# A change to a kernel

A Trainium2 kernel in raw Bass. Each change is traced through the code before it is run; then its result is given, and at the end why.

## The inputs

From the reference program:

~~~python
D_MODEL = 1024
BATCH = 1
SEQ = 256
DEPTH = 2
N_META = 16
N_A_LAYERS = DEPTH // 2
N_B_LAYERS = DEPTH - N_A_LAYERS
POOL_WINDOWS = (2, 4, 8, 16)
N_POOL_GROUPS = len(POOL_WINDOWS)
POOL_GROUP_DIM = D_MODEL // N_POOL_GROUPS
HEAD_DIM = 64
N_Q_HEADS = D_MODEL // HEAD_DIM
N_KV_HEADS = max(1, N_Q_HEADS // 8)
GROUP = N_Q_HEADS // N_KV_HEADS
ATTN_DIM = N_Q_HEADS * HEAD_DIM
KV_DIM = N_KV_HEADS * HEAD_DIM
WINDOW = 128
BLOCK = 128
N_BUCKETS = 32
MAX_DISTANCE = 128
D_FF = (((8 * D_MODEL + 2) // 3 + 255) // 256) * 256
EPS = 1e-6
PAD_FRONT = (-N_META) % BLOCK
DEPTH_2 = 1
CHUNK = 64
P_DIM = 256
SB_HEAD_DIM = 64
SB_WIDTH = 3 * D_MODEL // 8
SB_HEADS = SB_WIDTH // SB_HEAD_DIM
SB_QBLOCK = 128
ML_HEADS = 4
ML_WIDTH = 3 * D_MODEL // 8
ML_HEAD_DIM = ML_WIDTH // ML_HEADS
CONV_K = 4
SGU_WIDTH = D_MODEL - SB_WIDTH - ML_WIDTH
SGU_GROUPS = 4
SGU_GROUP_DIM = SGU_WIDTH // SGU_GROUPS
SGU_BLOCK = 128
N_GROUPS = 4
EXPERTS_PER_GROUP = 8
TOP_K = 2
MOE_BLOCK = 512
def setup_inputs(seed=0):
    out = dict(first_inputs(seed))
    for name, value in second_inputs(seed + 1).items():
        if name != "x":
            out[name + "_2"] = value
    return out
def setup_inputs(seed=0):
    import zlib
    import numpy as np
    out = dict(_drawn_inputs(seed))
    spreads = {}
    factors = {'b_k': 8.0,
     'b_q': 3.921,
     'sinks': 8.0,
     'conv_b_2': 8.0,
     'igate_b_2': 64.0,
     'mnorm_g_2': 5.521,
     'sb_out_g_2': 3.532,
     'sgu_ln_g_2': 4.418,
     'sgu_ln_b_2': 21.963,
     'sgu_b_2': 5.511,
     'sgu_out_g_2': 4.475,
     'norm2_g_2': 2.727,
     'router_gb_2': 5.296,
     'router_eb_2': 8.0,
     'ple_norm_g_2': 64.0}
    for name, (base, spread) in spreads.items():
        noise = np.random.default_rng([zlib.crc32(name.encode()), seed]).standard_normal(out[name].shape)
        drawn = base * np.exp(spread * noise) if base else spread * noise
        out[name] = __import__('jax').numpy.asarray(drawn.astype(out[name].dtype))
    for name, factor in factors.items():
        out[name] = (out[name] * factor).astype(out[name].dtype)
    return out
~~~

## The kernel

This version passes the check below. Parts that the changes do not touch are left out, as marked.

~~~python
import numpy as np
import concourse.bass as bass
from concourse import mybir
from contextlib import ExitStack
F32 = mybir.dt.float32
F32R = mybir.dt.float32r
BF16 = mybir.dt.bfloat16
I32 = mybir.dt.int32
ACT = mybir.ActivationFunctionType
ALU = mybir.AluOpType
AX = mybir.AxisListType
P = 128
D = 1024
KD = D // P
N_META = 16
SEQ = 256
T = N_META + SEQ
NB = SEQ // P
# ... lines 19 to 23 left out
HD = 64
HEADS_PER_GROUP = 4
EPS = 1e-6
NEG = -1e30
SB_H = 6
SB_W = SB_H * HD
SB_C = SB_W // P
ML_H = 4
ML_D = 96
# ... lines 33 to 38 left out
FEW = 64
# ... lines 40 to 52 left out
FIRST = {}
_t = 0
for _name, _n, _ in STREAM:
    FIRST[_name] = _t
    _t += _n
SPLIT = [(_name, _p) for _name, _n, _ in STREAM if _name != "w_pool" for _p in range(2 * _n)]
SPLIT.insert(SPLIT.index(("w_q", 2)), ("w_kv", 0))
NUMBER = {_piece: _i for _i, _piece in enumerate(SPLIT)}
FIRST_PIECE = {_name: NUMBER[_name, 0] for _name, _ in SPLIT}
TRANSFERS = {"w_q": 4, "w_o": 4}
MORE, _more = {}, [0] * SLOTS
for _name, _n, _ in STREAM:
# ... lines 65 to 70 left out
NORMS = [("mixpre0", 8), ("mixpost0", 8), ("ffnpre0", 8), ("ffnpost0", 8), ("pre1", 8),
         ("mixpost1", 8), ("ffnpre1", 8), ("ffnpost1", 8), ("norm1", 8), ("sb_out", SB_C),
         ("norm2", 8), ("ple", 8), ("final", 8)]
NORM, SQ0 = {}, {}
_s = 0
for _i, (_name, _n) in enumerate(NORMS):
    NORM[_name], SQ0[_name] = _i, _s
    _s += _n
SUMMED = {"mixpost0": 4, "ffnpre0": 6, "ffnpost0": 7, "pre1": 6, "mixpost1": 7, "ffnpre1": 6, "ffnpost1": 7,
# ... lines 80 to 118 left out
def bass_two_blocks(nc, a, out):
    bias_rows = nc.dram_tensor("bias_rows", (NH, 3 * P), F32, kind="Internal").ap()
    ctx = ExitStack()
    with ctx:
# ... lines 123 to 125 left out
        def sem(name):
            if name not in sems:
                sems[name] = ctx.enter_context(nc.semaphore(name))
            return sems[name]
# ... lines 130 to 145 left out
        hs = sb("hs", [P, KD, T])
        mix = sb("mix", [P, KD, T])
# ... lines 148 to 156 left out
        ones = sb("ones", [P, P])
# ... lines 158 to 162 left out
        with ExitStack() as turn:
            xh = sb("xh", [P, 9, SEQ], F32R, turn)
            xl = sb("xl", [P, 9, SEQ], F32R, turn)
# ... lines 166 to 191 left out
        ps = ctx.enter_context(nc.psum_tensor("ps", [P, 8, 512], F32))
# ... lines 193 to 228 left out
        ob = take(ML_H, SEQ)
# ... lines 230 to 232 left out
        e1 = take(2, 3 * P)
        sp = take(2, 3 * P)
        aw = take(2, 3 * P)
        yaT = take(SB_C, SEQ)
        yb = take(ML_H, SEQ)
# ... lines 238 to 259 left out
        def V(name, i=0, rows=P):
            return vec[0:rows, VCOL[name] + i:VCOL[name] + i + 1]
        def R(name, n, at=0):
# ... lines 263 to 268 left out
        def ring_steps(eng, name, body, first=0, last=None):
# ... lines 270 to 302 left out
        def wait_hs(eng, k, c):
            eng.wait_ge(hs_add(c), k * (KD // 2) + c // 2 + 1)
# ... lines 305 to 319 left out
        def split_buffer(name, i, j):
            p = i * 2 + j if type(i) is int else 4 + j
            k = BUFFER[name, p]
            if k >= 2:
                high, low = third if k == 2 else fourth
                return high[:, :], low[:, :]
            return wh[:, k, :], wl[:, k, :]
# ... lines 327 to 354 left out
        def _(sp_):
            sp_.dma_start(hs[:, :, :], a["hT"]).then_inc(sem("hs_loaded"), 16)
# ... lines 357 to 429 left out
            sp_.wait_ge(sem("y_split"), 9)
            sp_.dma_start(wproj, a["w_proj"].rearrange("a p n -> p (a n)")).then_inc(sem("proj_loaded"), 16)
            for slot, i in ((0, 1), (1, 2), (2, 2), (3, 3)):
                done, count = tile_done("w_out", i)
                sp_.wait_ge(sem(done), count)
                experts(slot // CHUNKS, slot % CHUNKS)
            sp_.wait_ge(sem("wout_psum"), KD)
# ... lines 437 to 441 left out
            for i, count in ((0, (TEAMS - 2) * CHUNKS + 1), (1, (TEAMS - 1) * CHUNKS)):
                sp_.wait_ge(sem("chunk_used"), count)
                slot, _ = tile_at(FIRST["w_ple"] + i)
                sp_.dma_start(ring[:, slot, 0:4096], a["w_ple"][i:i + 1, :, :].rearrange("a p n -> p (a n)"))\
                   .then_inc(sem(f"tile_ready{slot}"), 16)
            for c in range(KD):
                sp_.wait_ge(sem("out_ready"), c + 1)
                sp_.dma_start(out[:, c, :], mix[:, c, 0:SEQ]).then_inc(sem("out_stored"), 16)
# ... lines 450 to 469 left out
        def residual_add(eng, k, cols, c):
            n = cols.stop - cols.start
            eng.wait_ge(sem("delta_ready"), k * KD + c + 1)
            eng.tensor_tensor(hs[:, c, cols], hs[:, c, cols], mix[:, c, 0:n], ALU.add).then_inc(hs_add(c), 1)
# ... lines 474 to 523 left out
        def _(pool):
            chain = Chain(pool, "pool_chain")
            pool.memset(ones[:, :], 1.0).then_inc(sem("ones_ready"), 1)
# ... lines 527 to 531 left out
            first = 2 * P
# ... lines 533 to 555 left out
            for s in range(2):
                pool.memset(zpre[s][0:ML_D, :, 0:3], 0.0).then_inc(sem("zpre_padded"), 1)
# ... lines 558 to 568 left out
            pool.wait_ge(sem("y_split"), 9)
# ... lines 570 to 579 left out
        def r_of(name):
            return rstd[:, NORM[name] % 2, :]
        def square(act, name, c, src, n, rows=P, **kw):
# ... lines 583 to 589 left out
            act.activation(square_at(name, c)[0:rows, 0:n], src, ACT.Square, **kw).then_inc(sem("sq_ready"), 1)
        def rsqrt(act, chain, name, width, n):
            r = r_of(name)[:, 0:n]
            act.wait_ge(sem("sq_used"), SQ0[name] + dict(NORMS)[name])
            chain(act.activation(r, ps[:, 6, 0:n], ACT.Ln, scale=1.0 / width, bias=EPS))
            act.activation(r, r, ACT.Exp, scale=-0.5).then_inc(sem("r_ready"), 1)
# ... lines 596 to 601 left out
        def split_hi(act, name, slot, rnd, i, j, size):
# ... lines 603 to 605 left out
            high, _ = split_buffer(name, i, j)
            for to, src in parts_of(name, high, ring[:, slot, j * size:(j + 1) * size], size):
                ins = act.activation(to, src, ACT.Copy)
            ins.then_inc(sem("hi_done"), 1)
        def split_lo(dve, name, slot, rnd, i, j, size):
            piece = NUMBER[name, i * 2 + j] if type(i) is int else i * 2 + (FIRST_PIECE[name] + j)
            dve.wait_ge(sem("hi_done"), piece + 1)
            high, low = split_buffer(name, i, j)
            w = ring[:, slot, j * size:(j + 1) * size]
            for (to, src), (h, _) in zip(parts_of(name, low, w, size), parts_of(name, high, w, size)):
                ins = dve.tensor_tensor(to, src, h.bitcast(F32), ALU.subtract)
            ins.then_inc(sem("lo_done"), 1)
        def kv_hi(act):
            act.wait_ge(sem("kv_loaded"), 6 * 16)
            buffer_free(act, "w_kv", 0, 0)
            act.activation(split_buffer("w_kv", 0, 0)[0], wkv, ACT.Copy).then_inc(sem("hi_done"), 1)
        def kv_lo(dve):
            dve.wait_ge(sem("hi_done"), NUMBER["w_kv", 0] + 1)
# ... lines 624 to 629 stand in the diff
            slot, rnd = tile_at(FIRST[name] + i)
            return [(slot, rnd, i, j, size) for j in range(2)]
        HEAD_PAIRS = NH // 2
        def keys_of(t):
            return (0, N_META + P) if t < 2 else (N_META, 2 * P)
        BY_HEAD = (0, 2, 1, 3)
        def score_bank(t):
            return ps[:, t % 2, t // 2 * SEQ:(t // 2 + 1) * SEQ]
        def weights_of(u, t):
            return lg[u % 4 // 2][:, u % 2 * 4 + t, :]
        def wo_out(act, c):
            act.wait_ge(sem("wo_psum"), c + 1)
            act.activation(mix[:, c, 0:SEQ], wo_bank(c), ACT.Identity, bias=V("b_o", c))\
               .then_inc(sem("mix_ready"), 1)
            square(act, "mixpost1", c, wo_bank(c), SEQ, bias=V("b_o", c))
        def conv_sigmoid(i):
            at = 4 + i % 2 * 2
            return mix[0:ML_D, at:at + 2, 0:SEQ]
        def sb_out_bank(c):
            return ps[:, 5 + c % 2 * 2, 0:SEQ]
        def y_chunks():
            return [(yaT[:, c, :], P) for c in range(SB_C)] + [(ycT[:, c, :], P) for c in range(NB)] \
                + [(yb[0:ML_D, h, :], ML_D) for h in range(ML_H)]
        def z_parts(parts, n):
            bank = ps[:, n % Z_BANKS, :]
            kind, i = parts
            if kind == "conv":
                return [(zpre[i // ML_H][0:ML_D, i % ML_H, 3:], bank[0:ML_D, 0:SEQ], ACT.Copy, {})]
            if kind == "ob":
                return [(ob[0:ML_D, i, :], bank[0:ML_D, 0:SEQ], ACT.Copy, {})]
            if kind == "gate":
                return [(gt[0:ML_H, i, :], bank[0:ML_H, 0:SEQ], ACT.Identity,
                         {"bias": V("fgate_b" if i else "igate_b", 0, ML_H)})]
            if kind == "qa":
                return [(qaT[:, i, :], bank[:, 0:SEQ], ACT.Copy, {"scale": HD ** -0.5})]
# ... lines 665 to 675 left out
        def ffn_act(act, chain, l, n, cols):
            gu, dn, pre, post = f"w_gu{l}", f"w_dn{l}", f"ffnpre{l}", f"ffnpost{l}"
            x = xhT if l == 0 else xh
            for c in range(KD):
                wait_hs(act, 2 * l, c)
                act.activation(x[:, c, 0:n], hs[:, c, cols], ACT.Copy, scale=V(pre, c)).then_inc(sem("xh_ready"), 1)
# ... lines 682 to 685 left out
            def silu(f, j):
                act.wait_ge(sem("gr_ready"), f + (l * NF + 1))
                act.activation(mix[:, 2 + j, 0:n], mix[:, j, 0:n], ACT.Silu).then_inc(sem("silu_ready"), 1)
# ... lines 689 to 700 left out
            def leave(c):
                act.wait_ge(sem("dn_psum"), 2 * (l * KD + c) + 2)
                act.activation(mix[:, c, 0:n], ps[:, 4 + c % 2, 0:n], ACT.Copy).then_inc(sem("mix_ready"), 1)
# ... lines 704 to 715 left out
        def _(act):
# ... lines 717 to 735 left out
            for c in range(KD):
                wait_hs(act, 1, c)
                act.activation(xh[:, c, :], hs[:, c, N_META:], ACT.Copy, scale=V("mixpre1", c)).then_inc(sem("xh_ready"), 1)
                square(act, "pre1", c, hs[:, c, :], T)
            kv_hi(act)
            for c in range(KD):
                act.activation(xkh[:, c, :], hs[:, c, :], ACT.Copy, scale=V("kv_norm", c)).then_inc(sem("xkh_ready"), 1)
# ... lines 743 to 790 left out
            for c in range(KD):
                act.wait_ge(sem("xn_ready"), c + 1)
                act.activation(xh[:, c, :], mix[:, c, 0:SEQ], ACT.Copy).then_inc(sem("xh_ready"), 1)
            products = iter(enumerate(x for outs in Z_OUT for x in outs))
            def leave(results):
                for parts in results:
                    n, _ = next(products)
# ... lines 798 to 801 left out
            def sgu_spread():
                act.wait_ge(sem("sgu_centred"), 1)
                act.activation(mix[:, 0:2, 0:SG_W], vc, ACT.Square).then_inc(sem("sgu_sq"), 1)
                act.wait_ge(sem("sgu_var"), 1)
                chain(act.activation(small[:, 8:16], small[:, 8:16], ACT.Ln, scale=1.0 / SG_D, bias=EPS))
                act.activation(small[:, 8:16], small[:, 8:16], ACT.Exp, scale=-0.5).then_inc(sem("sgu_r"), 1)
            def sgu_norm():
# ... lines 809 to 814 left out
                act.activation(small[:, 16:18], small[:, 16:18], ACT.Exp, scale=-0.5).then_inc(sem("sgu_yr"), 1)
            def sb_step(i):
                if i < SB_H:
# ... lines 818 to 823 left out
                    act.activation(e, e, ACT.Ln, bias=1.0).then_inc(sem("sb_ln"), 1)
                if 1 <= i <= SB_H:
# ... lines 826 to 828 left out
                    act.activation(aw[:, (i - 1) % 2, :], ps[:, 3 + (i - 1) % 2, 0:3 * P], ACT.Exp).then_inc(sem("sb_exp"), 1)
                if i >= 3 and i % 2 == 1:
# ... lines 831 to 833 left out
                    square(act, "sb_out", c, sb_out_bank(c), SEQ)
            def sigmoid(v):
                chain(act.activation(v, v, ACT.Exp, scale=-1.0))
                chain(act.activation(v, v, ACT.Ln, bias=1.0))
                return act.activation(v, v, ACT.Exp, scale=-1.0)
            for piece in range(14):
                leave(Z_OUT[piece][:-2])
                if piece < 12:
                    split_hi(act, "w_z", *halves("w_z", piece // 2 + 1, PIECE)[piece % 2])
                leave(Z_OUT[piece][-2:])
                if piece == 1:
                    act.preload_act_table_set("natural_log_exp_and_others")
                if piece == 3:
                    sgu_spread()
                if piece == 6:
                    sgu_norm()
                if piece == 9:
                    act.wait_ge(sem("yc_psum"), 1)
                    act.activation(ycT.rearrange("p a b -> p (a b)"), ps[:, 7, :], ACT.Copy).then_inc(sem("yc_ready"), 1)
                if piece >= SB_FIRST:
                    sb_step(piece - SB_FIRST)
                if piece == 8:
                    chain(act.activation(gt[0:ML_H, 2, :], gt[0:ML_H, 1, :], ACT.Abs))
                    chain(act.activation(gt[0:ML_H, 2, :], gt[0:ML_H, 2, :], ACT.Exp, scale=-1.0))
                    act.activation(gt[0:ML_H, 2, :], gt[0:ML_H, 2, :], ACT.Ln, bias=1.0).then_inc(sem("gate_ln"), 1)
                if piece == 10:
                    act.wait_ge(sem("gate_m"), 1)
                    act.activation(gt[0:ML_H, 6, :], gt[0:ML_H, 6, :], ACT.Exp, scale=-1.0).then_inc(sem("em_ready"), 1)
                if piece >= 10:
                    i = piece - 10
                    act.wait_ge(sem("conv_bounded"), i + 1)
                    sigmoid(conv_sigmoid(i)).then_inc(sem("conv_sig"), 1)
            rsqrt(act, chain, "sb_out", SB_W, SEQ)
            act.wait_ge(sem("ob_bounded"), 1)
# ... lines 868 to 878 stand in the diff
                if h >= 2:
                    act.wait_ge(sem("ml_num"), h - 1)
                for b, cols in ((0, slice(0, SEQ)), (1, slice(SEQ, 3 * P))):
                    act.activation(aw[:, h % 2, cols], sp[:, h % 2, cols], ACT.Exp, scale=-1.0,
# ... lines 883 to 889 stand in the diff
                if SB_C <= j < SB_C + NB:
                    act.wait_ge(sem("yc_ready"), 1)
                else:
                    act.wait_ge(sem("y_fin"), j + 1 if j < SB_C else j + 1 - NB)
                act.activation(xh[0:rows, j, :], src, ACT.Copy).then_inc(sem("yh_ready"), 1)
            ml_decay(0)
            ml_floor(0)
            ml_decay(1)
            ml_floor(1)
# ... lines 899 to 911 stand in the diff
                ml_square(h)
                y_high(SB_C + NB + h - 2)
                ml_rsqrt(h)
            for h in (2, 3):
                y_high(SB_C + NB + h)
            for i in range(1, 4):
                for x in halves("w_out", i, 9 * P):
                    split_hi(act, "w_out", *x)
            for c in range(KD):
                wait_hs(act, 4, c)
                square(act, "norm2", c, hs[:, c, N_META:], SEQ)
# ... lines 923 to 935 left out
            def gathered(n):
                act.wait_ge(sem("gathered"), 2 * n + 1)
                first = n % 2 * 4
                act.activation(xb[n // 2 % 2][:, first:first + 2, :].rearrange("p a n -> p (a n)"), ps[:, 5, :], ACT.Copy)\
                   .then_inc(sem("xb_ready"), 1)
            def extra(b):
                count = busiest(act, b)
                with act.If(count > FEW):
                    with act.Fori(0, ROUNDS - 1) as r:
                        over = Over(act, r, b)
                        over.wait("pe", "low gathered")
# ... lines 947 to 978 left out
            for c in range(KD):
                wait_hs(act, 5, c)
                act.activation(xh[:, c, :], hs[:, c, N_META:], ACT.Copy, scale=V("ple", c)).then_inc(sem("xh_ready"), 1)
# ... lines 982 to 986 left out
            for c in range(KD):
                act.wait_ge(sem("ple_scaled"), c + 1)
                act.activation(mix[:, c, 0:SEQ], mix[:, c, 0:SEQ], ACT.Sigmoid).then_inc(sem("ple_sig"), 1)
# ... lines 990 to 1002 left out
        def stay_busy(pe, bank, n):
            weights, moving = cst[:, 0:P // 2].bitcast(BF16), cst[:, 0:SEQ].bitcast(BF16)
            for _ in range(n):
                pe.matmul(ps[:, bank, :], weights, moving, start=True, stop=True)
        def ffn_pe(pe, mm3, sum_squares, l, n):
# ... lines 1008 to 1010 left out
            def piece(i, j):
                f = i * 2 + j
                pe.wait_ge(sem("lo_done"), f + (base + 1))
# ... lines 1014 to 1036 left out
            pe.wait_ge(sem("lo_done"), base + 2)
# ... lines 1038 to 1051 left out
            for c in range(KD):
                if c >= 2:
                    pe.wait_ge(sem("sq_ready"), SQ0[post] + c - 1)
                for j in range(2):
                    pe.wait_ge(sem("lo_done"), base + 2 * c + j + 1)
# ... lines 1057 to 1069 left out
        def _(pe):
            mm = pe.matmul
            def sum_squares(name, c, n, rows=P):
                k, last, summed = SQ0[name] + c, dict(NORMS)[name] - 1, SUMMED.get(name, 0)
                if c < summed - 1:
                    return
                first = c == max(summed - 1, 0)
                if first and NORM[name]:
                    pe.wait_ge(sem("r_ready"), NORM[name])
# ... lines 1079 to 1085 left out
                mm(ps[:, 6, 0:n], ones[0:rows, :], src, start=first, stop=(c == last)).then_inc(sem("sq_used"), summed if c < summed else 1)
            def mm3(o, w, x, first, last, swap=False):
                (wh_, wl_), (xh_, xl_) = w, x
                for n, (p, q) in enumerate(((wh_, xh_), (wl_, xh_), (wh_, xl_))):
                    if swap:
                        p, q = q, p
                    ins = mm(o, p, q, start=first and n == 0, stop=last and n == 2)
                return ins
# ... lines 1094 to 1098 left out
            mm(ps[0:NH, 7, 0:P], relb[:, :], C("buckets", rows=32), start=True, stop=True).then_inc(sem("brow_psum"), 1)
# ... lines 1100 to 1118 left out
            pe.wait_ge(sem("lo_done"), FIRST_PIECE["w_q"] + 2)
# ... lines 1120 to 1133 left out
            pe.wait_ge(sem("lo_done"), NUMBER["w_kv", 0] + 1)
# ... lines 1135 to 1140 left out
            def query(c):
                pe.wait_ge(sem("lo_done"), NUMBER["w_q", c // 2] + 1)
# ... lines 1143 to 1152 left out
            def scores(u):
                if u >= 4:
                    pe.wait_ge(sem("q_ready"), u + 1)
                for j in range(2):
                    rows = slice(j * HD, j * HD + HD)
                    if u:
                        pe.wait_ge(sem("lg_ready"), 4 * (u - 1) + 2 * j + 2)
                    for t in (j, 2 + j):
                        first, n = keys_of(t)
# ... lines 1162 to 1186 left out
            def project(c, k):
                if k == 0:
                    pe.wait_ge(sem("lo_done"), NUMBER["w_o", c // 2] + 1)
                pe.wait_ge(sem("o_ready"), k + 1)
                first = (k % 2 * 4 + k // 2) * 256 + c % 2 * P
# ... lines 1192 to 1250 left out
            def sb_scores(h):
                rows = slice(h % 2 * HD, h % 2 * HD + HD)
                pe.wait_ge(sem("z_evac"), z_done("ka", SB_C - 1))
# ... lines 1254 to 1266 left out
            def sb_values(h):
# ... lines 1268 to 1271 left out
                if h == 4:
                    pe.wait_ge(sem("sq_ready"), SQ0["sb_out"] + 1)
# ... lines 1274 to 1279 left out
            for i, outs in enumerate(Z_OUT):
                piece = FIRST_PIECE["w_z"] + i
                pe.wait_ge(sem("lo_done"), piece + 1)
                high, low = split_buffer("w_z", i // 2, i % 2)
                for q, (kind, b) in enumerate(outs):
# ... lines 1285 to 1287 left out
                    for k in range(KD):
                        pe.wait_ge(sem("x_ready"), 3 * KD + k + 1)
                        if kind in Z_TOKENS:
                            at = slice(k * 256, k * 256 + 256)
                            t = slice(b * P, b * P + P)
                            ins = mm3(bank[:, 0:256], (high[:, at], low[:, at]),
                                      (xh[:, k, t], xl[:, k, t]), k == 0, k == KD - 1, swap=True)
                        else:
                            first, m = z_cols(outs, q)
                            at = slice(k * 256 + first, k * 256 + first + m)
                            ins = mm3(bank[0:m, 0:SEQ], (high[:, at], low[:, at]),
                                      (xh[:, k, 0:SEQ], xl[:, k, 0:SEQ]), k == 0, k == KD - 1)
# ... lines 1300 to 1312 left out
            for c in range(SB_C):
                sum_squares("sb_out", c, SEQ)
            pe.wait_ge(sem("gate_g"), 1)
            pe.wait_ge(sem("sb_exp"), SB_H)
            for b in range(NB):
                ins = pe.transpose(ps[:, 3, b * ML_H:(b + 1) * ML_H], gt[0:ML_H, 3, b * P:(b + 1) * P], C("ident", ML_H, ML_H))
            ins.then_inc(sem("gcol_psum"), 1)
            pe.wait_ge(sem("em_ready"), 1)
            def ml_scores(h):
                if h >= 2:
                    pe.wait_ge(sem("ml_max"), 2 * h - 2)
                    pe.wait_ge(sem("ml_em"), h - 1)
                mm(ps[:, 4 + h % 2, :], ident[0:ML_H, h:h + 1].to_broadcast([ML_H, P]),
                   gt[0:ML_H, 5:7, :].rearrange("p a t -> p (a t)"), start=True, stop=True).then_inc(sem("ml_bc"), 1)
                if h == 0:
                    pe.wait_ge(sem("z_evac"), Z_COUNT)
                    pe.wait_ge(sem("cv_ready"), ML_H)
                if h >= 2:
                    pe.wait_ge(sem("ml_w"), h - 1)
                q, k, s = cv[0:ML_D, h, :], cv[0:ML_D, ML_H + h, :], ps[:, h % 2, :]
                mm(s[:, 0:SEQ], k[:, 0:P], q, start=True, stop=True)
                mm(s[:, SEQ:3 * P], k[:, P:SEQ], q[:, P:SEQ], start=True, stop=True).then_inc(sem("ml_s"), 1)
            def ml_values(h):
                pe.wait_ge(sem("ml_w"), h + 1)
                if h == 0:
# ... lines 1338 to 1344 stand in the diff
                    mm(o[:, at + P:at + SEQ], lhs0, w[:, P:SEQ], start=True, stop=False)
                    ins = mm(o[:, at + P:at + SEQ], lhs1, w[:, SEQ:3 * P], start=False, stop=True)
# ... lines 1347 to 1379 stand in the diff
            for b in range(NB):
                for k in range(KD):
                    pe.wait_ge(sem("xn_ready"), KD + k + 1)
                    ins = mm(ps[:, 0, b * 36:(b + 1) * 36], mix[:, k, b * P:(b + 1) * P], rw[:, k, :],
                             start=(k == 0), stop=(k == KD - 1))
            ins.then_inc(sem("router_psum"), 1)
            for b in range(NB):
                for c in range(KD):
                    q = b * 2 + c // 4
                    ins = pe.transpose(ps[:, 1 + q, c % 4 * P:c % 4 * P + P], mix[:, c, b * P:(b + 1) * P], ident)
# ... lines 1390 to 1403 left out
            mm(ps[:, 5, NE:2 * NE], ones[:, :], oh(2)[:, 0, :], start=True, stop=False)
            mm(ps[:, 5, NE:2 * NE], C("strict"), oh(2)[:, 1, :], start=False, stop=True)
            mm(ps[:, 5, 2 * NE:3 * NE], ones[:, :], oh(2)[:, 0, :], start=True, stop=False)
            mm(ps[:, 5, 2 * NE:3 * NE], ones[:, :], oh(2)[:, 1, :], start=False, stop=True).then_inc(sem("rank_psum"), 1)
            def pick(out, c, select):
                at = slice(c * P, (c + 1) * P)
# ... lines 1410 to 1427 left out
            def gate_up(b, c, x):
                for i in range(KD // GU_CHUNKS):
                    k = c * (KD // GU_CHUNKS) + i
                    for j in range(TEAM):
                        rows = slice(j * FEW, (j + 1) * FEW)
# ... lines 1433 to 1439 left out
            def down(b):
                for k in range(2):
                    for i in range(2):
                        for j in range(TEAM):
                            rows = slice(j * FEW, (j + 1) * FEW)
# ... lines 1445 to 1535 left out
            pe.wait_ge(sem("lo_done"), FIRST_PIECE["w_ple"] + 1)
            pe.wait_ge(sem("hi_done"), FIRST_PIECE["w_ple"] + 2)
# ... lines 1538 to 1546 left out
            for c in range(4):
                if c == 2:
                    pe.wait_ge(sem("lo_done"), FIRST_PIECE["w_ple"] + 2)
                for k in range(KD):
                    pe.wait_ge(sem("x_ready"), 4 * KD + k + 1)
                    high, low = ple_weights(c, k)
# ... lines 1553 to 1556 left out
            for c in range(4, KD):
                pe.wait_ge(sem("lo_done"), FIRST_PIECE["w_ple"] + c // 2 + 1)
# ... lines 1559 to 1567 left out
        def post_apply(dve, k, norm, cols):
            n = cols.stop - cols.start
            dve.wait_ge(sem("r_ready"), NORM[norm] + 1)
            for c in range(KD):
                dve.wait_ge(sem("mix_ready"), k * KD + c + 1)
                normed(dve, mix[:, c, 0:n], mix[:, c, 0:n], norm, c, r_of(norm)[:, 0:n]).then_inc(sem("delta_ready"), 1)
                residual_add(dve, k, cols, c)
        def x_low(dve, u, c, full, high, low):
            dve.wait_ge(sem("xh_ready"), u * KD + c + 1)
            dve.tensor_tensor(low, full, high.bitcast(F32), ALU.subtract).then_inc(sem("x_ready"), 1)
        def ffn_dve(dve, l, n, cols):
# ... lines 1579 to 1586 left out
            dve.wait_ge(sem("r_ready"), NORM[pre] + 1)
            def gate(f, j):
                dve.wait_ge(sem("gu_psum"), f + (l * NF + 1))
                dve.tensor_tensor(mix[:, j, 0:n], ps[:, 2 * j, 0:n], r, ALU.mult).then_inc(sem("gr_ready"), 1)
            def up(j):
                dve.tensor_tensor(mix[:, 4 + j, 0:n], ps[:, 2 * j + 1, 0:n], r, ALU.mult).then_inc(sem("up_ready"), 1)
# ... lines 1593 to 1709 left out
        def _(dve):
            chain = Chain(dve, "dve_chain")
            dve.wait_ge(sem("consts_loaded"), 32)
            for j in range(2):
                rows = slice(j * HD, (j + 1) * HD)
# ... lines 1715 to 1717 left out
            dve.wait_ge(sem("r_ready"), 1)
            for c in range(KD):
                normed(dve, hp[:, c, PADT:], hs[:, c, :], "mixpre0", c, r_of("mixpre0")).then_inc(sem("h_ready"), 1)
# ... lines 1721 to 1734 left out
            dve.wait_ge(sem("r_ready"), NORM["pre1"] + 1)
# ... lines 1736 to 1749 left out
            def by_token():
                dve.wait_ge(sem("kv_psum"), 3)
                b_v = R("b_v", P)
                dve.tensor_tensor(vtok[0:N_META, 0, :], ps[0:N_META, 7, 0:P], b_v[0:N_META, :], ALU.add).then_inc(sem("v_ready"), 1)
# ... lines 1754 to 1763 left out
            def logits(u):
# ... lines 1765 to 1768 left out
                for t in BY_HEAD:
                    n, first = keys_of(t)[1], P - N_META if t < 2 else 0
# ... lines 1771 to 1784 left out
            def shares(u):
                k = 4 * u
                dve.wait_ge(sem("exp_ready"), 5 * (u + 1))
                den = small[:, 96 + k:100 + k]
                chain(dve.tensor_tensor(den, den, small[:, 64 + k:68 + k], ALU.add))
                chain(dve.reciprocal(den, den))
                for t in BY_HEAD:
                    v = weights_of(u, t)[:, 0:keys_of(t)[1]]
                    dve.tensor_scalar(v, v, den[:, t:t + 1], None, ALU.mult).then_inc(sem("p_ready"), 1)
# ... lines 1794 to 1820 left out
            for x in halves("w_z", 0, PIECE):
                split_lo(dve, "w_z", *x)
            def norm_input(name):
                dve.wait_ge(sem("r_ready"), NORM[name] + 1)
                for c in range(KD):
                    normed(dve, mix[:, c, 0:SEQ], hs[:, c, N_META:], name, c, r_of(name)[:, 0:SEQ])\
                        .then_inc(sem("xn_ready"), 1)
            norm_input("norm1")
            for c in range(KD):
                x_low(dve, 3, c, mix[:, c, 0:SEQ], xh[:, c, :], xl[:, c, :])
            groups = vc.rearrange("p b (g c) -> p (b g) c", c=SG_D)
            NG = NB * SG
            g4 = [gt[0:ML_H, i, :] for i in range(7)]
# ... lines 1834 to 1838 left out
            def sgu_variance():
                dve.wait_ge(sem("sgu_sq"), 1)
                dve.tensor_reduce(small[:, 8:8 + NG].rearrange("p (b g) -> p b g", g=SG),
                                  mix[:, 0:2, 0:SG_W].rearrange("p b (g c) -> p b g c", c=SG_D), AX.X, ALU.add)\
# ... lines 1843 to 1850 left out
            def sgu_gated():
                dve.wait_ge(sem("sgu_psum"), 1)
                for g in range(SG):
                    u = uc[:, :, g * SG_D:(g + 1) * SG_D]
                    dve.scalar_tensor_tensor(u, ps[:, 7, g * P:(g + 1) * P].rearrange("p (b c) -> p b c", b=NB), V("sgu_b", g), u,
                                             ALU.add, ALU.mult).then_inc(sem("sgu_y"), 1)
            def sgu_scaled():
                dve.wait_ge(sem("sgu_yr"), 1)
                for b in range(NB):
                    dve.scalar_tensor_tensor(uc[:, b, :], uc[:, b, :], small[:, 16 + b:17 + b], R("sgu_out", SG_W),
                                             ALU.mult, ALU.mult).then_inc(sem("sgu_out"), 1)
            def ml_gates():
                dve.wait_ge(sem("gate_ln"), 1)
                chain(dve.tensor_scalar(g4[1], g4[1], 0.0, None, ALU.min))
                chain(dve.tensor_tensor_scan(g4[4], g4[1], g4[2], 0.0, ALU.add, ALU.subtract))
# ... lines 1866 to 1872 stand in the diff
                    dve.wait_ge(sem("sb_E"), i - 1)
                s = sp[:, i % 2, :]
                chain(dve.scalar_tensor_tensor(s, ps[:, 3 + i % 2, 0:3 * P], 0.0, e1[:, i % 2, :], ALU.max, ALU.add))
                diag = s.rearrange("p (a b) -> p a b", a=3)[:, 0:3:2, :]
                dve.tensor_tensor(diag, diag, C("strict").unsqueeze(1).to_broadcast([P, 2, P]), ALU.mult)\
                   .then_inc(sem("sb_sp"), 1)
            def conv_silu(i):
                j = 2 * i
                dve.wait_ge(sem("conv_sig"), i + 1)
                dve.tensor_tensor(cv[0:ML_D, j:j + 2, :], cv[0:ML_D, j:j + 2, :], conv_sigmoid(i), ALU.mult)\
# ... lines 1883 to 1885 left out
            for piece in range(2, 18):
                if piece < 14:
                    split_lo(dve, "w_z", *halves("w_z", piece // 2, PIECE)[piece % 2])
                for work_ in behind.get(piece, []):
                    work_()
                if 0 <= piece - 2 - SB_FIRST < SB_H:
                    sb_softplus(piece - 2 - SB_FIRST)
                if 13 <= piece < 13 + ML_H:
                    conv_silu(piece - 13)
                if 11 <= piece < 11 + ML_H:
                    for j in range(2 * (piece - 11), 2 * (piece - 11) + 2):
                        conv(dve, chain, j, "conv_done")
                    i = piece - 11
# ... lines 1899 to 1901 left out
                    dve.tensor_scalar(conv_sigmoid(i), cv[0:ML_D, 2 * i:2 * i + 2, :], -80.0, None, ALU.max)\
                       .then_inc(sem("conv_bounded"), 1)
            dve.wait_ge(sem("z_evac"), Z_COUNT)
            dve.tensor_scalar(ob[0:ML_D, :, :], ob[0:ML_D, :, :], -80.0, None, ALU.max).then_inc(sem("ob_bounded"), 1)
            dve.wait_ge(sem("gcol_psum"), 1)
            dve.tensor_copy(small[:, 20:20 + NB * ML_H], ps[:, 3, 0:NB * ML_H]).then_inc(sem("gcol_ready"), 1)
            dve.wait_ge(sem("gcol_ready"), 1)
            def ml_maxima(h):
# ... lines 1910 to 1912 left out
                for b, cols in ((0, slice(0, SEQ)), (1, slice(SEQ, 3 * P))):
                    at = 20 + ML_H * b + h
                    dve.tensor_scalar(sp[:, h % 2, cols], ps[:, 4 + h % 2, b * P:SEQ], small[:, at:at + 1], None, ALU.max)\
                       .then_inc(sem("ml_max"), 1)
            def ml_weights(h):
                dve.wait_ge(sem("ml_s"), h + 1)
                dve.wait_ge(sem("ml_d"), h + 1)
# ... lines 1920 to 1940 stand in the diff
            for c in range(SB_C):
                normed(dve, yaT[:, c, :], yaT[:, c, :], "sb_out", c, r_of("sb_out")[:, 0:SEQ]).then_inc(sem("y_fin"), 1)
            def y_low(j):
                src, rows = y_chunks()[j]
                dve.wait_ge(sem("yh_ready"), j + 1)
                dve.tensor_tensor(xl[0:rows, j, :], src, xh[0:rows, j, :].bitcast(F32), ALU.subtract)\
                   .then_inc(sem("y_split"), 1)
            ml_maxima(1)
# ... lines 1949 to 1967 stand in the diff
            for h in (2, 3):
                y_low(SB_C + NB + h)
            for c in range(KD):
# ... lines 1971 to 1977 stand in the diff
            def gathered(n):
                dve.wait_ge(sem("gathered"), 2 * n + 2)
                first = n % 2 * 4 + 2
                dve.tensor_copy(xb[n // 2 % 2][:, first:first + 2, :].rearrange("p a n -> p (a n)"), ps[:, 6, :])\
                   .then_inc(sem("xb_ready_d"), 1)
            def extra(b):
                count = busiest(dve, b)
                with dve.If(count > FEW):
                    with dve.Fori(0, ROUNDS - 1) as r:
# ... lines 1987 to 1993 left out
                        over.wait("pe", "high gathered")
# ... lines 1995 to 2053 left out
            dve.wait_ge(sem("r_ready"), NORM["ple"] + 1)
            dve.wait_ge(sem("pp_ready"), KD)
            def gate_add(c):
                dve.wait_ge(sem("ple_sig"), c + 1)
                chain(dve.tensor_tensor(mix[:, c, 0:SEQ], mix[:, c, 0:SEQ], ppT[:, c, :], ALU.mult))
                dve.tensor_tensor(hs[:, c, N_META:], hs[:, c, N_META:], mix[:, c, 0:SEQ], ALU.add).then_inc(hs_add(c), 1)
# ... lines 2060 to 2068 left out
            dve.wait_ge(sem("r_ready"), NORM["final"] + 1)
# ... lines 2070 to 2087 left out
def kernel(**inputs):
# ... lines 2089 to 2098 left out
    def put(name, v, rows=P):
# ... lines 2100 to 2133 left out
        at = CCOL["invcnt"] + g * PADT
# ... lines 2135 to 2154 left out
    at, part = 0, {}
# ... lines 2156 to 2162 left out
    ob = part["ob"]
# ... lines 2164 to 2191 left out
~~~

## The check

Each version is built for the chip and then run in the instruction-level simulator with its race detector on. The run must end, and the outputs must be finite and agree with the reference within bounds. A version can fail by a data race, a semaphore race, a deadlock, NaN or inf, wrong values, a read of memory that it has not written, or a refusal by the build. The simulator fills memory that was never written with NaN and refuses most reads of bytes that still belong to an earlier tile.

## Change 1, to the kernel above

~~~diff
--- before.py
+++ after.py
@@ -624,6 +624,11 @@
             high, low = split_buffer("w_kv", 0, 0)
             dve.tensor_tensor(low, wkv, high.bitcast(F32), ALU.subtract).then_inc(sem("lo_done"), 1)
         PLE_BANK = (4, 5, 7, 0, 1, 2, 3, 4)
+        WOUT_BANK = (4, 5, 0, 1)
+        def ml_out(h):
+            return ps[0:ML_D, 3 + 4 * (h % 2), :]
+        def ml_sum(h):
+            return ps[0:ML_D, 2, h % 2 * SEQ:(h % 2 + 1) * SEQ]
         def wo_bank(c):
             return ps[:, (c + 2) % 4, 0:SEQ]
         def halves(name, i, size):
@@ -868,11 +873,11 @@
             sigmoid(ob[0:ML_D, :, :]).then_inc(sem("ob_ready"), 1)
             r4 = mix[0:ML_D, ML_H:2 * ML_H, 0:SEQ]
             def ml_square(h):
-                act.wait_ge(sem("ml_h"), h + 1)
-                act.activation(mix[0:ML_D, h, 0:SEQ], yb[0:ML_D, h, :], ACT.Square).then_inc(sem("ml_sq"), 1)
+                act.wait_ge(sem("ml_num"), h + 1)
+                act.activation(mix[0:ML_D, h, 0:SEQ], ml_out(h)[:, 0:SEQ], ACT.Square).then_inc(sem("ml_sq"), 1)
             def ml_rsqrt(h):
                 act.wait_ge(sem("ml_ss"), h + 1)
-                chain(act.activation(r4[:, h, :], ps[0:ML_D, 2, 0:SEQ], ACT.Ln, scale=1.0 / ML_D, bias=EPS))
+                chain(act.activation(r4[:, h, :], ml_sum(h), ACT.Ln, scale=1.0 / ML_D))
                 act.activation(r4[:, h, :], r4[:, h, :], ACT.Exp, scale=-0.5).then_inc(sem("ml_r"), 1)
             def ml_decay(h):
                 act.wait_ge(sem("ml_max"), 2 * h + 2)
@@ -883,7 +888,7 @@
                                    bias=small[:, 20 + ML_H * b + h:21 + ML_H * b + h]).then_inc(sem("ml_exp"), 1)
             def ml_floor(h):
                 if h >= 2:
-                    act.wait_ge(sem("ml_h"), h - 1)
+                    act.wait_ge(sem("ml_ss"), h - 1)
                 act.activation(e1[0:ML_D, h % 2, 0:SEQ], ps[0:ML_D, 4 + h % 2, SEQ:2 * SEQ], ACT.Copy).then_inc(sem("ml_em"), 1)
             def y_high(j):
                 src, rows = y_chunks()[j]
@@ -899,13 +904,13 @@
             for x in halves("w_out", 0, 9 * P):
                 split_hi(act, "w_out", *x)
             ml_decay(2)
+            ml_square(0)
             for j in range(SB_C + NB):
                 y_high(j)
-            ml_square(0)
+            ml_decay(3)
+            ml_square(1)
             ml_floor(2)
-            ml_decay(3)
             ml_rsqrt(0)
-            ml_square(1)
             ml_floor(3)
             ml_rsqrt(1)
             for h in (2, 3):
@@ -1338,7 +1343,8 @@
                     pe.wait_ge(sem("gcol_ready"), 1)
                 if h >= 2:
                     pe.wait_ge(sem("ml_h"), h - 1)
-                w, o = aw[:, h % 2, :], ps[0:ML_D, 3 + 4 * (h % 2), :]
+                    pe.wait_ge(sem("ml_sq"), h - 1)
+                w, o = aw[:, h % 2, :], ml_out(h)
                 v = slice(h * ML_D, (h + 1) * ML_D)
                 for lhs0, lhs1, at in ((vb[:, 0, v], vb[:, 1, v], 0), (ones[:, 0:ML_D], ones[:, 0:ML_D], SEQ)):
                     mm(o[:, at:at + P], lhs0, w[:, 0:P], start=True, stop=True)
@@ -1347,33 +1353,44 @@
                 ins.then_inc(sem("ml_num"), 1)
             def ml_squares(h):
                 pe.wait_ge(sem("ml_sq"), h + 1)
-                if h:
-                    pe.wait_ge(sem("ml_r"), h)
-                mm(ps[0:ML_D, 2, 0:SEQ], ones[0:ML_D, 0:ML_D], mix[0:ML_D, h, 0:SEQ], start=True, stop=True)\
-                    .then_inc(sem("ml_ss"), 1)
+                pe.wait_ge(sem("ml_h"), h + 1)
+                if h >= 2:
+                    pe.wait_ge(sem("ml_r"), h - 1)
+                mm(ml_sum(h), ones[0:ML_D, 0:ML_D], mix[0:ML_D, h, 0:SEQ], start=True, stop=False)
+                mm(ml_sum(h), ones[0:ML_D, 0:ML_D], e1[0:ML_D, h % 2, 0:SEQ], start=False, stop=True).then_inc(sem("ml_ss"), 1)
+            def wout(c, first, last):
+                pe.wait_ge(sem("lo_done"), FIRST_PIECE["w_out"] + c + 1)
+                high, low = split_buffer("w_out", c // 2, c % 2)
+                if first == 0 and c >= 4:
+                    wait_hs(pe, 4, c - 4)
+                for k, (_, rows) in enumerate(y_chunks()):
+                    if not first <= k < last:
+                        continue
+                    pe.wait_ge(sem("y_split"), k + 1)
+                    at = slice(k * P, (k + 1) * P)
+                    ins = mm3(ps[:, WOUT_BANK[c % 4], 0:SEQ], (high[0:rows, at], low[0:rows, at]),
+                              (xh[0:rows, k, :], xl[0:rows, k, :]), k == 0, k == 8)
+                if last == 9:
+                    ins.then_inc(sem("wout_psum"), 1)
+            stay_busy(pe, 7, 6)
             ml_scores(0)
+            stay_busy(pe, 7, 4)
             ml_scores(1)
+            stay_busy(pe, 7, 4)
             ml_values(0)
             ml_scores(2)
             ml_values(1)
             ml_scores(3)
-            for h in range(2, ML_H):
-                ml_squares(h - 2)
-                ml_values(h)
-            for h in range(2, ML_H):
+            ml_squares(0)
+            ml_values(2)
+            ml_squares(1)
+            ml_values(3)
+            for h in (2, 3):
+                pe.wait_ge(sem("ml_em"), h + 1)
+                wout(h - 2, 0, SB_C + NB)
                 ml_squares(h)
             for c in range(KD):
-                piece = FIRST_PIECE["w_out"] + c
-                pe.wait_ge(sem("lo_done"), piece + 1)
-                high, low = split_buffer("w_out", c // 2, c % 2)
-                if c >= 4:
-                    wait_hs(pe, 4, c - 4)
-                for k, (_, rows) in enumerate(y_chunks()):
-                    pe.wait_ge(sem("y_split"), k + 1)
-                    at = slice(k * P, (k + 1) * P)
-                    ins = mm3(ps[:, c % 4, 0:SEQ], (high[0:rows, at], low[0:rows, at]),
-                              (xh[0:rows, k, :], xl[0:rows, k, :]), k == 0, k == 8)
-                ins.then_inc(sem("wout_psum"), 1)
+                wout(c, SB_C + NB if c < 2 else 0, 9)
             for c in range(KD):
                 sum_squares("norm2", c, SEQ)
             stay_busy(pe, 7, 4)
@@ -1866,7 +1883,8 @@
                 dve.tensor_tensor(g4[3], g4[0], g4[4], ALU.subtract).then_inc(sem("gate_g"), 1)
                 dve.wait_ge(sem("gate_g"), 1)
                 chain(dve.tensor_tensor_scan(g4[5], g4[3], g4[3], 0.0, ALU.max, ALU.max))
-                dve.tensor_tensor(g4[6], g4[4], g4[5], ALU.add).then_inc(sem("gate_m"), 1)
+                chain(dve.tensor_tensor(g4[6], g4[4], g4[5], ALU.add))
+                dve.tensor_scalar(g4[6], g4[6], -48.0, None, ALU.max).then_inc(sem("gate_m"), 1)
             def sb_softplus(i):
                 dve.wait_ge(sem("sb_ln"), i + 1)
                 if i >= 2:
@@ -1920,21 +1938,21 @@
                 w = aw[:, h % 2, :]
                 dve.scalar_tensor_tensor(w, ps[:, h % 2, 0:3 * P], ML_D ** -0.5, w, ALU.mult, ALU.mult)\
                    .then_inc(sem("ml_w"), 1)
-            def ml_quotient(h):
-                dve.wait_ge(sem("ml_num"), h + 1)
+            def ml_divisor(h):
+                dve.wait_ge(sem("ml_sq"), h + 1)
                 dve.wait_ge(sem("ml_em"), h + 1)
-                den = e1[0:ML_D, h % 2, 0:SEQ]
-                o = ps[0:ML_D, 3 + 4 * (h % 2), :]
+                den, o = e1[0:ML_D, h % 2, 0:SEQ], ml_out(h)
                 chain(dve.tensor_tensor(den, o[:, SEQ:2 * SEQ], den, ALU.max))
                 chain(dve.scalar_tensor_tensor(den, o[:, SEQ:2 * SEQ], -1.0, den, ALU.mult, ALU.max))
-                chain(dve.reciprocal(den, den))
-                dve.tensor_tensor(yb[0:ML_D, h, :], o[:, 0:SEQ], den, ALU.mult).then_inc(sem("ml_h"), 1)
+                if h == 0:
+                    dve.wait_ge(sem("ob_ready"), 1)
+                dve.scalar_tensor_tensor(yb[0:ML_D, h, :], o[:, 0:SEQ], V("mnorm", h, ML_D), ob[0:ML_D, h, :], ALU.mult, ALU.mult)
+                dve.scalar_tensor_tensor(den, den, EPS, den, ALU.mult, ALU.mult).then_inc(sem("ml_h"), 1)
             def ml_output(h):
                 dve.wait_ge(sem("ml_r"), h + 1)
-                dve.wait_ge(sem("ob_ready"), 1)
+                dve.wait_ge(sem("ml_h"), h + 1)
                 y = yb[0:ML_D, h, :]
-                chain(dve.scalar_tensor_tensor(y, y, V("mnorm", h, ML_D), mix[0:ML_D, ML_H + h, 0:SEQ], ALU.mult, ALU.mult))
-                dve.tensor_tensor(y, y, ob[0:ML_D, h, :], ALU.mult).then_inc(sem("y_fin"), 1)
+                dve.tensor_tensor(y, y, mix[0:ML_D, ML_H + h, 0:SEQ], ALU.mult).then_inc(sem("y_fin"), 1)
             ml_maxima(0)
             dve.wait_ge(sem("r_ready"), NORM["sb_out"] + 1)
             dve.wait_ge(sem("ya_ready"), SB_C)
@@ -1949,19 +1967,21 @@
             ml_weights(0)
             ml_weights(1)
             ml_maxima(2)
-            ml_quotient(0)
+            ml_divisor(0)
             ml_maxima(3)
             ml_weights(2)
-            ml_quotient(1)
-            ml_output(0)
+            ml_divisor(1)
+            for x in halves("w_out", 0, 9 * P)[0:1]:
+                split_lo(dve, "w_out", *x)
             ml_weights(3)
-            for x in halves("w_out", 0, 9 * P):
+            for x in halves("w_out", 0, 9 * P)[1:2]:
                 split_lo(dve, "w_out", *x)
-            ml_quotient(2)
-            ml_output(1)
-            ml_quotient(3)
             for j in range(SB_C + NB):
                 y_low(j)
+            ml_divisor(2)
+            ml_output(0)
+            ml_output(1)
+            ml_divisor(3)
             for h in (2, 3):
                 y_low(SB_C + NB + h - 2)
                 ml_output(h)
@@ -1971,7 +1991,7 @@
                 if c + 2 < KD:
                     split_lo(dve, "w_out", *halves("w_out", (c + 2) // 2, 9 * P)[c % 2])
                 dve.wait_ge(sem("wout_psum"), c + 1)
-                dve.tensor_tensor(hs[:, c, N_META:], hs[:, c, N_META:], ps[:, c % 4, 0:SEQ], ALU.add)\
+                dve.tensor_tensor(hs[:, c, N_META:], hs[:, c, N_META:], ps[:, WOUT_BANK[c % 4], 0:SEQ], ALU.add)\
                    .then_inc(hs_add(c), 1)
             norm_input("norm2")
             routing(dve, chain)
~~~

### Trace

1. Hunks in order.
- H1: adds `WOUT_BANK = (4, 5, 0, 1)`, `ml_out(h)` (bank 3 or 7) and `ml_sum(h)` (bank 2, columns 0:256 for even h, 256:512 for odd h).
- H2: ACT `ml_square` waits `ml_num` and reads `ml_out(h)[:, 0:SEQ]`; `ml_rsqrt` reads `ml_sum(h)` without bias.
- H3: `ml_floor` waits `ml_ss >= h-1` instead of `ml_h`.
- H4: ACT order becomes decay2, square0, y_high 0..4, decay3, square1, floor2, rsqrt0, floor3, rsqrt1.
- H5: PE `ml_values` gains `ml_sq >= h-1`.
- H6: `ml_squares` accumulates two matmuls (`mix`, `e1`) and waits `ml_r >= h-1` only for h >= 2; `wout` is split in two parts; three `stay_busy` calls on bank 7 are added; PE order changes.
- H7: `g4[6]` is clamped at -48.
- H8: `ml_divisor` replaces `ml_quotient`; `ml_output` shrinks.
- H9: DVE order changes.
- H10: the residual add reads `WOUT_BANK`.

2. Banks 3 and 7, ACT against DVE. `ml_square(h)` reads `ml_out(h)` after `ml_num >= h+1`. `ml_divisor(h)` waits `ml_sq >= h+1`, so its reads follow ACT's. PE rewrites in `ml_values(h+2)` after `ml_h >= h+1` and `ml_sq >= h+1`. For h=2 both values are 1, which covers divisor0 and square0 on bank 3. For h=3 both are 2. Square2 waits `ml_num >= 3`, which lies behind divisor0. No overlap remains.

3. `e1` slot h%2. ACT writes it in floor(h), DVE updates it in divisor(h) after `ml_em >= h+1`, and PE reads it in `ml_squares(h)` after `ml_h >= h+1`. Floor(h+2) waits `ml_ss >= h+1`, raised on the matmul that reads `e1`. The last divisor instruction reads `den` written by a `chain(...)` instruction. `ml_output` now waits `ml_h >= h+1`, raised by the instruction after the `yb` write on the in-order DVE queue. Closed.

4. Bank 2, PE against ACT. Old code: `if h: pe.wait_ge(sem("ml_r"), h)`, so every write followed the previous `ml_rsqrt`. New code waits `ml_r >= h-1` for h >= 2 only. Does anything else order squares(h) against the `Ln` read in rsqrt(h-1)?
- h=1: squares1 writes bank 2, partitions 0:96, columns 256:512. Its waits are `ml_sq >= 2` and `ml_h >= 2`. ACT issues square1, floor2, then rsqrt0, so `ml_sq = 2` precedes rsqrt0. `ml_h = 2` comes from divisor1, whose waits are `ml_sq >= 2` and `ml_em >= 2` (floor1). Earlier on DVE, weights2 depends on decay2 and maxima3 on `ml_bc`. Earlier on PE, values2 waits `ml_w >= 3`, `ml_h >= 1`, `ml_sq >= 1`. None of these lies behind rsqrt0.
- In the other direction, rsqrt0 waits only `ml_ss >= 1`, and floor2 before it waits the same value. Floor3 waits `ml_ss >= 2` but comes after rsqrt0.
- So PE's write to columns 256:512 and ACT's read of columns 0:256 share bank 2 and quadrants 0 to 2 with no order either way. The Trainium skill, "PSUM — Partial Sum Buffer", states that two engines on one bank and quadrant collide even at disjoint columns, and that guarding goes by bank and quadrant, not by address.
- h=2: waits `ml_r >= 1` and `ml_em >= 3`. Square2 follows rsqrt1 on ACT, so `ml_sq >= 3` covers rsqrt1 as far as ACT completes in queue order.
- h=3: `ml_sq >= 4` comes from square3, issued after rsqrt2. Covered likewise.
The fault is at h=1: squares1 against rsqrt0.

5. Does the passing code already tolerate same-bank pairs? `score_bank(t)` halves a bank, but the halves serve t and t+2 behind `lg_ready` waits by head. The `gathered` readers use banks 5 and 6, one per engine. The new wait `ml_sq` in `ml_divisor` itself separates ACT and DVE at bank level. Nothing printed weakens step 4.

6. `stay_busy(pe, 7, …)` writes all of bank 7 before `ml_scores(0)`. Earlier readers of bank 7:
- The `ycT` copy at piece 9 precedes `em_ready` (piece 10) on ACT, and PE waits `em_ready >= 1`.
- `sb_out_bank(1)` is 5+2 = bank 7. Its ACT square is behind `sum_squares("sb_out", c)`, whose wait lines are left out.
- The evacuation of `sb_out_bank(1)` into `yaT` (signalled by `ya_ready`) is left out, so its order against these matmuls cannot be traced.
- `sgu_gated` on DVE precedes `gate_g` only if `behind` orders it so; `sgu_out` feeds the transposes behind `yc_psum`, so it lies earlier in any case.
The value `Z_BANKS` is left out. Values1 later rewrites bank 7 with `start=True` in matmul program order.

7. `wout(0, 0, 5)` writes bank 4 after `ml_em >= 3`: floor2, the last ACT read of bank 4, is done. DVE maxima2 reads bank 4 before the `split_lo` that raises `lo_done`, which `wout` waits for. `wout(1, 0, 5)` writes bank 5 after `ml_em >= 4`, and maxima3 also precedes its `split_lo`. The groups in banks 4 and 5 stay open while squares2 and squares3 use `start=True` in bank 2, a different bank, so the written-bits survive. The continuations run k=5..8 with `k == 0` false and stop at k=8.

8. `wout(2)` and `wout(3)` write banks 0 and 1, last read by weights2 and weights3. PE has waited `ml_w >= 4` in values3. For c=4..7, `wait_hs(pe, 4, c-4)` covers the same bank, since `WOUT_BANK[c % 4]` repeats with period 4. `wout_psum` rises once per c, in order 0..7, matching the DVE wait `c + 1`.

9. Deadlock. ACT decay3 needs `ml_max >= 8` and `ml_num >= 2`. Maxima3 follows divisor0 (square0 already issued) and needs scores3's broadcast, which needs `ml_max >= 4`, `ml_em >= 2`. y_high 0..2 need `y_fin` 1..3, raised before maxima1. Floor2 needs squares0, which needs scores3's `ml_w >= 2`, `ml_sq >= 1`, `ml_h >= 1`. Floor3 needs squares1, behind values2 (weights2) and divisor1 (square1). `wout(0,0,5)` needs y_low 0..4, issued before divisor2. Divisor2 needs square2, behind rsqrt1 and squares1; all reachable. Divisor3 needs square3, behind rsqrt2 and squares2, which needs divisor2. No cycle. Piece order of `lo_done` and `y_split` is unchanged.

10. Values. With h = num/den, h·rsqrt(mean(h²)+EPS) equals num·rsqrt(mean(num²)+EPS·den²). The ones matmul sums 96 rows of `EPS*den*den`, and the scale 1/96 restores EPS·den². The clamp keeps `em` at most e^48 ≈ 7e20; `(den*EPS)*den` ≈ 5e35, times 96 ≈ 5e37, finite in fp32. Each divisor instruction has one PSUM tensor input. The algebra holds.

11. Weighing. Counts, arithmetic and progress close. The unordered pair on bank 2 at h=1 exists on every schedule and follows from printed lines: the removed `ml_r >= h` wait was the only edge between rsqrt0 and squares1. The bytes are disjoint, so detection depends on the check treating the bank as the unit, which the check's failure list includes. The bank 7 question in step 6 stays open and points to the same class. The forecast is a data race as a PSUM bank conflict.

Verdict before the run: it fails with a data race (chance of passing: 22 in 100).

### Result

The version failed with a data race.

~~~text
PsumBankConflict: PSUM bank conflict (core 0): PE WRITE(ps) and the earlier Activation READ(ps) both use PSUM bank 2, partitions 0-31, and nothing orders them: the earlier instruction is Activation instruction #486 and engine PE is only synchronized with Activation instructions through #484.
Prior Instruction I-1660 : ACT Activation wait:S[ml_ss]>=1 out=[dt.float32@mix_set+1088:[[2176, 96], [1, 256]]] in=[dt.float32@ps_set+1024:[[4096, 96], [1, 256]], 0, 0.010416666666666666, 0] func=ActivationFunctionType.Ln  update:S[act_chain]++1
Current Instruction I-6546 :  PE Matmult wait:S[ml_h]>=2 out=[dt.float32@ps_set+1280:[[4096, 96], [1, 256]]] in=[dt.float32@mix_set+272:[[2176, 96], [1, 256]], dt.float32@ones_set:[[128, 96], [1, 96]]] start_tensor_calc=True stop_tensor_calc=False tile_size=(128, 128) tile_position=(0, 0) 
~~~

## Trying a fix

Step 4 found this: I-6546, `ml_squares(1)` behind `ml_h` 2, writes PSUM bank 2 while I-1660, the `Ln` of `ml_rsqrt(0)`, reads it; PE knows Activation through #484, not #486. Restoring `ml_r >= h` supplies the edge; another bank might have left-out users.

~~~diff
--- before.py
+++ after.py
@@ -1355,6 +1355,6 @@
                 pe.wait_ge(sem("ml_sq"), h + 1)
                 pe.wait_ge(sem("ml_h"), h + 1)
-                if h >= 2:
-                    pe.wait_ge(sem("ml_r"), h - 1)
+                if h:
+                    pe.wait_ge(sem("ml_r"), h)
                 mm(ml_sum(h), ones[0:ML_D, 0:ML_D], mix[0:ML_D, h, 0:SEQ], start=True, stop=False)
                 mm(ml_sum(h), ones[0:ML_D, 0:ML_D], e1[0:ML_D, h % 2, 0:SEQ], start=False, stop=True).then_inc(sem("ml_ss"), 1)
~~~

`ml_r >= 1` is raised by the `Exp` that follows the chained `Ln`, so `ml_squares(1)` comes after the read of bank 2; h=2 and h=3 get the same explicit edge. No cycle arises: `ml_rsqrt(0)` needs only `ml_ss >= 1` and `ml_square(1)`, and `floor(3)` stands behind it. What remains is a hidden fault later, in the split `wout` over banks 4, 5, 0 and 1, or in the values; the traced waits there hold. Chance of passing: 85 in 100.

The patched version passed the check.

The run confirms that the restored edge closes the fault and that the check finds no second one behind it; the patched version was not run on a chip. The patch cures the fault. It gives up the overlap of `ml_squares(1)` with the `Ln` of `ml_rsqrt(0)`, which two halves of one bank never allowed. As `ml_r` is raised by the `Exp`, the matmul waits for that instruction too, although it does not touch PSUM. For h=2 and h=3 the wait repeats an order that `ml_sq` already gave. The remark on another bank rests on left-out lines.

## Why change 1 failed

The rule comes from the Trainium skill, "PSUM — Partial Sum Buffer": two engines on one bank and quadrant collide even at disjoint columns. Before the change the wait `if h: pe.wait_ge(sem("ml_r"), h)` protected bank 2, and so did the ScalarE order: `ml_square(1)`, which raises the `ml_sq` that `ml_squares(1)` waits for, came after `ml_rsqrt(0)`. The change removed both.

By that page a run on the chip goes wrong when the two accesses overlap in time, with a `PSUM_COLLISION` error and mostly wrong reads (not run).

The trace in hindsight. The forecast before the first run was right, and step 4 decided it. Step 11 is false where it calls the removed `ml_r >= h` wait the only edge between rsqrt0 and squares1: in the old order square1 followed rsqrt0 on ACT, so the `ml_sq >= 2` wait was a second edge, and the reordering in H4 removed it. Step 10 is slightly off in giving each divisor instruction one PSUM tensor input, since the last one, on `den` alone, has none.

Step 6 left the `stay_busy` writes to bank 7 open, because the `yaT` evacuation, the `sum_squares` waits and `Z_BANKS` are left out. The patched version keeps those calls, so the simulator finds no fault there. Step 5's remark on `score_bank`, step 6's placing of `sgu_gated` and step 9's wait in `ml_maxima` also rested on left-out lines. Step 11's doubt is settled: the message goes by bank and partitions although the columns are disjoint. The check's failure list does not say this, contrary to step 11; it names a data race and says nothing of banks. The trace named no second fault, and the patched version shows none.

To carry over. When a change double-buffers a PSUM result and loosens a wait from h to h-1, check that the two buffers lie in different banks or quadrants. Two column halves of one bank, on the same quadrants, still need an order between the accesses of the two engines, by this wait or by another edge that gives it.
